# A change to a kernel

A Trainium2 kernel in Tile for eight cores. Each change is traced through the code before it is run; then its result is given, and at the end why.

## The inputs

From the reference program:

~~~python
D_MODEL = 1024
BATCH = 1
SEQ = 1024
DEPTH = 1
RET_HEADS = 4
RET_HEAD_DIM = 128
RET_WIDTH = RET_HEADS * RET_HEAD_DIM
RET_CHUNK = 128
SWA_Q_HEADS = 8
SWA_KV_HEADS = 2
SWA_HEAD_DIM = 64
SWA_WIDTH = SWA_Q_HEADS * SWA_HEAD_DIM
SWA_KV_WIDTH = SWA_KV_HEADS * SWA_HEAD_DIM
WINDOW = 128
MIX_WIDTH = RET_WIDTH + SWA_WIDTH
IN_COLS = 4 * RET_WIDTH + SWA_WIDTH + 2 * SWA_KV_WIDTH
ROPE_THETA = 10000.0
PEER_HEADS = 8
PEER_N_KEYS = 128
PEER_N_EXPERTS = PEER_N_KEYS * PEER_N_KEYS
PEER_QUERY_DIM = 256
PEER_HALF = PEER_QUERY_DIM // 2
PEER_TOPK = 16
PEER_TOKEN_BLOCK = 128
LN_EPS = 1e-5
GN_EPS = 1e-6
ALPHA = (2.0 * DEPTH) ** 0.25
BETA = (8.0 * DEPTH) ** -0.25
NEG_INF = -1e30
kernel_name = "hymba_retnet_swa_peer_deepnorm"
_drawn_inputs = setup_float32
def setup_float32(seed: int = 0) -> dict:
    key = jax.random.key(0)
    ks = jax.random.split(key, 13)
    f32 = jnp.float32
    col_scale = jnp.concatenate([
        jnp.ones((2 * RET_WIDTH,), f32),
        jnp.full((RET_WIDTH,), BETA, f32),
        jnp.ones((RET_WIDTH,), f32),
        jnp.ones((SWA_WIDTH + SWA_KV_WIDTH,), f32),
        jnp.full((SWA_KV_WIDTH,), BETA, f32),
    ])
    x = jax.random.normal(ks[0], (BATCH, SEQ, D_MODEL), f32)
    w_in = jax.random.normal(ks[1], (DEPTH, D_MODEL, IN_COLS), f32) * (D_MODEL ** -0.5) * col_scale
    ret_gn_w = 1.0 + 0.02 * jax.random.normal(ks[2], (DEPTH, RET_WIDTH), f32)
    swa_sinks = 0.5 * jax.random.normal(ks[3], (DEPTH, SWA_Q_HEADS), f32)
    w_out = jax.random.normal(ks[4], (DEPTH, MIX_WIDTH, D_MODEL), f32) * (MIX_WIDTH ** -0.5) * BETA
    ln1_w = 1.0 + 0.02 * jax.random.normal(ks[5], (DEPTH, D_MODEL), f32)
    ln1_b = 0.02 * jax.random.normal(ks[6], (DEPTH, D_MODEL), f32)
    w_pq = jax.random.normal(ks[7], (DEPTH, D_MODEL, PEER_HEADS * PEER_QUERY_DIM), f32) * (D_MODEL ** -0.5)
    peer_sub_keys = jax.random.normal(ks[8], (DEPTH, PEER_HEADS, 2, PEER_N_KEYS, PEER_HALF), f32) * (PEER_HALF ** -0.5)
    peer_u = jax.random.normal(ks[9], (DEPTH, PEER_N_EXPERTS, D_MODEL), f32) * (D_MODEL ** -0.5) * BETA
    peer_v = jax.random.normal(ks[10], (DEPTH, PEER_N_EXPERTS, D_MODEL), f32) * BETA
    ln2_w = 1.0 + 0.02 * jax.random.normal(ks[11], (DEPTH, D_MODEL), f32)
    ln2_b = 0.02 * jax.random.normal(ks[12], (DEPTH, D_MODEL), f32)
    return {"x": x, "w_in": w_in, "ret_gn_w": ret_gn_w, "swa_sinks": swa_sinks, "w_out": w_out,
            "ln1_w": ln1_w, "ln1_b": ln1_b, "w_pq": w_pq, "peer_sub_keys": peer_sub_keys,
            "peer_u": peer_u, "peer_v": peer_v, "ln2_w": ln2_w, "ln2_b": ln2_b}
def setup_float32(seed=0):
    import zlib
    import numpy as np
    out = dict(_drawn_inputs(seed))
    spreads = {}
    factors = {'ret_gn_w': 5.7, 'swa_sinks': 8.0, 'ln2_w': 2.829, 'ln2_b': 2.887}
    for name, (base, spread) in spreads.items():
        noise = np.random.default_rng([zlib.crc32(name.encode()), seed]).standard_normal(out[name].shape)
        drawn = base * np.exp(spread * noise) if base else spread * noise
        out[name] = __import__('jax').numpy.asarray(drawn.astype(out[name].dtype))
    for name, factor in factors.items():
        out[name] = (out[name] * factor).astype(out[name].dtype)
    return out
def setup_inputs():
    return {k: jnp.asarray(v).astype(jnp.bfloat16) for k, v in setup_float32(0).items()}
~~~

## The kernel

This version passes the check below.

~~~python
import numpy as np
import ml_dtypes
import concourse.bass as bass
import concourse.tile as tile
from concourse import mybir
from concourse.kernels.custom_comms.mesh import (
    tile_mesh_allgather_device,
    tile_mesh_alltoall_device,
    tile_mesh_reducescatter_device,
)
F32 = mybir.dt.float32
BF = mybir.dt.bfloat16
U32 = mybir.dt.uint32
ALU = mybir.AluOpType
ACT = mybir.ActivationFunctionType
AX = mybir.AxisListType
GROUPS = [list(range(8))]
P = 128
ALPHA = 2.0 ** 0.25
LN_EPS = 1e-5
GN_EPS = 1e-6
CORES = ("core_a", "core_b", "hbm")
PAIR_ROWS = [16 // (a + 1) for a in range(16)]
PAIR_START = [sum(PAIR_ROWS[:a]) for a in range(16)]
NPAIR = sum(PAIR_ROWS)
NS = 32
ND = P - NS
def input_shard_spec():
    return {
        "peer_v": (None, CORES, None),
    }
def _tables():
    log_g = np.log(1.0 - 2.0 ** (-5.0 - np.arange(4, dtype=np.float64)))
    t = np.arange(P, dtype=np.float64)
    def rope(pos, d):
        inv = 1.0 / (10000.0 ** (np.arange(0, d, 2, dtype=np.float64) / d))
        ang = pos[:, None] * inv[None, :]
        c, s = np.cos(ang), np.sin(ang)
        return np.concatenate([c, c], 1), np.concatenate([-s, s], 1)
    tabs, masks = [], []
    for c in range(8):
        pos = c * P + t
        cr, sr = rope(pos, 128)
        cs, ss = rope(pos, 64)
        cp, sp = rope(pos - P, 64)
        sc = 64 ** -0.5
        vs = np.exp(-(t[:, None] + 1) * log_g[None, :]) * 128 ** -0.5
        send = np.broadcast_to(np.exp(-c * P * log_g)[None, :], (P, 4))
        recv = np.broadcast_to(np.exp(c * P * log_g)[None, :], (P, 4))
        mj = np.broadcast_to((np.arange(8) < c).astype(np.float64)[None, :], (P, 8))
        eps = GN_EPS * np.exp(-2 * (t[:, None] + 1) * log_g[None, :])
        tabs.append(np.concatenate([cr, sr, cs, ss, cs * sc, ss * sc, cp, sp, vs, send, recv, mj, eps], 1))
        rel = (t[:, None] + P) - np.arange(2 * P)[None, :]
        ok = (rel >= 0) & (rel < P)
        if c == 0:
            ok = ok & (np.arange(2 * P)[None, :] >= P)
        masks.append(np.where(ok, 0.0, -1e30))
    f32 = np.stack(tabs).astype(np.float32)
    mask = np.stack(masks).astype(ml_dtypes.bfloat16)
    iota = np.broadcast_to(np.arange(P)[None, :], (P, P))
    start = np.broadcast_to(np.array(PAIR_START)[None, :], (P, 16))
    dstart = np.broadcast_to(np.diff(np.array(PAIR_START), prepend=0)[None, :], (P, 16))
    iota2 = np.repeat(iota, 2, axis=1)
    sel = np.zeros((P, P))
    sel[np.arange(P) % 8, np.arange(P)] = 1.0
    cst = np.concatenate([np.eye(P), np.triu(np.ones((P, P))), iota2, start, dstart, sel], 1).astype(ml_dtypes.bfloat16)
    avg = (np.arange(P)[:, None] // 8 == np.arange(P)[None, :] // 8) / 8.0
    return f32, mask, cst, avg.astype(np.float32)
def bc(ap, axis, n):
    shape = list(ap.shape)
    shape.insert(axis, n)
    return ap.unsqueeze(axis).to_broadcast(shape)
def kernel(tc, ins, outs):
    nc = tc.nc
    x, w_in, w_out, w_pq = ins["x"][0], ins["w_in"][0], ins["w_out"][0], ins["w_pq"][0]
    keys, pu, pv = ins["peer_sub_keys"][0], ins["peer_u"][0], ins["peer_v"][0]
    out = outs[0][0]
    f32_np, mask_np, cst_np, avg_np = _tables()
    NT = f32_np.shape[2]
    t_f32 = nc.inline_tensor(f32_np, "t_f32")
    t_mask = nc.inline_tensor(mask_np, "t_mask")
    t_cst = nc.inline_tensor(cst_np, "t_cst")
    t_avg = nc.inline_tensor(avg_np, "t_avg")
    V, S, G, T = nc.vector, nc.scalar, nc.gpsimd, nc.tensor
    import contextlib
    with contextlib.ExitStack() as es:
        cp = es.enter_context(tc.sbuf_pool(name="cp", bufs=1))
        big = es.enter_context(tc.sbuf_pool(name="big", bufs=1))
        es1 = es.enter_context(contextlib.ExitStack())
        wk = es1.enter_context(tc.sbuf_pool(name="p1", bufs=1))
        p1 = wk
        ps = es.enter_context(tc.psum_pool(name="ps", bufs=1))
        def psum(tag, shape, dt=F32, bufs=2):
            return ps.tile(shape, dt, name=tag, tag=tag, bufs=bufs)
        pid = nc.sync.partition_id()
        prev = nc.sync.snap(nc.s_max(pid - 1, 0)) if hasattr(nc, "s_max") else None
        early = big.tile([P, 8192], BF, name="early", tag="hA")
        wgrp = {}
        for nm, lo, hi in (("rk", 512, 1024), ("rv", 1024, 1536), ("sq", 2048, 2560), ("rq", 0, 512), ("rg", 1536, 2048),
                           ("skv", 2560, 2816)):
            wgrp[nm] = (p1.tile([P, 8, hi - lo], BF, name="w_" + nm, tag="w_" + nm), lo, hi)
        wv = w_in.rearrange("(k p) c -> p k c", p=P)
        def load_win(nm):
            t, lo, hi = wgrp[nm]
            for k in range(0, 8, 4 if nm == "skv" else 2):
                kk = k + (4 if nm == "skv" else 2)
                nc.sync.dma_start(out=t[:, k:kk, :], in_=wv[:, k:kk, lo:hi])
        xo = p1.tile([P, 1024], BF, name="xo")
        nc.sync.dma_start(out=xo[:], in_=x[bass.ds(pid * P, P), :])
        cst = cp.tile([P, cst_np.shape[1]], BF, name="cst")
        nc.sync.dma_start(out=cst[:], in_=t_cst[:, :])
        ident, triu, iota2 = cst[:, 0:128], cst[:, 128:256], cst[:, 256:512].rearrange("p (i u) -> p i u", u=2)
        startT, dstartT, sel = cst[:, 512:528], cst[:, 528:544], cst[0:8, 544:672]
        iota16 = iota2[:, 0:16, 0]
        load_win("rk")
        tab = p1.tile([P, NT], F32, name="tab")
        nc.sync.dma_start(out=tab[:], in_=t_f32[bass.ds(pid, 1), :, :].rearrange("o p n -> p (o n)"))
        o = 0
        def tk(n):
            nonlocal o
            o += n
            return tab[:, o - n:o]
        cr, sr, cs, ss, csq, ssq, cpv, spv = tk(128), tk(128), tk(64), tk(64), tk(64), tk(64), tk(64), tk(64)
        vs, send, recv, mj, epsr = tk(4), tk(4), tk(4), tk(8), tk(4)
        load_win("rv")
        xp = p1.tile([P, 1024], BF, name="xp", tag="xp")
        nc.sync.dma_start(out=xp[:], in_=x[bass.ds(((pid + 7) % 8) * P, P), :])
        load_win("skv")
        maskb = p1.tile([P, 256], BF, name="maskb")
        nc.sync.dma_start(out=maskb[:], in_=t_mask[bass.ds(pid, 1), :, :].rearrange("o p n -> p (o n)"))
        sink = cp.tile([P, 8], BF, name="sink")
        nc.sync.dma_start(out=sink[:], in_=ins["swa_sinks"][0:1, :].to_broadcast([P, 8]))
        load_win("sq")
        load_win("rq")
        gnw = p1.tile([P, 512], BF, name="gnw")
        nc.sync.dma_start(out=gnw[:], in_=ins["ret_gn_w"][0:1, :].to_broadcast([P, 512]))
        load_win("rg")
        wout = p1.tile([P, 8, 1024], BF, name="wout")
        wov = w_out.rearrange("(k p) c -> p k c", p=P)
        for k in (4, 5, 6, 7, 0, 1, 2, 3):
            nc.sync.dma_start(out=wout[:, k, :], in_=wov[:, k, :])
        lnc = cp.tile([8, 4, 128], BF, name="lnc")
        for i, nm in enumerate(("ln1_w", "ln1_b", "ln2_w", "ln2_b")):
            nc.sync.dma_start(out=lnc[:, i, :], in_=ins[nm][0].rearrange("(k p) -> k p", p=P))
        UT = big.tile([P, 16, 8, 128], BF, name="UT", tag="UT")
        ust = []
        for i, nm in enumerate(("rk", "rv", "sq", "rq")):
            ust.append(p1.tile([P, 4, 1024], BF, name=f"ust{i}", tag="w_" + nm))
            for j in range(4):
                nc.sync.dma_start(out=ust[i][:, j, :], in_=pu[bass.ds(pid * 2048 + (4 * i + j) * P, P), :])
        keyn = p1.tile([P, 16, 128], BF, name="keyn", tag="w_skv")
        nc.sync.dma_start(out=keyn[:], in_=keys.rearrange("h q k d -> (h q k) d").rearrange("(p r) d -> p r d", p=P))
        avg = cp.tile([P, P], F32, name="avg")
        nc.sync.dma_start(out=avg[:], in_=t_avg[:, :])
        wpq = big.tile([P, 8, 2048], BF, name="wpq", tag="R3")
        wpv = w_pq.rearrange("(k p) c -> p k c", p=P)
        wpd = []
        for i in range(4):
            for k in range(0, 8, 2):
                wpd.append(nc.sync.dma_start(out=wpq[:, k:k + 2, 512 * i:512 * (i + 1)],
                                             in_=wpv[:, k:k + 2, 512 * i:512 * (i + 1)]))
        halfn = cp.tile([P, 16], F32, name="halfn")
        G.memset(halfn[:], -0.5)
        es_m = es1.enter_context(contextlib.ExitStack())
        ET = mybir.EngineType
        es_m.enter_context(tc.manual_schedule(engines={ET.PE, ET.DVE, ET.Activation}))
        def transpose8(dst, src_ap, eng, n=8):
            tp = psum("tp", [P, n, 128], BF)
            for k in range(n):
                T.transpose(tp[:, k, :], src_ap[:, k * 128:(k + 1) * 128], ident)
            if eng is S:
                S.copy(dst, tp[:])
            else:
                V.tensor_copy(dst, tp[:])
        def ut(i, eng):
            transpose8(UT[:, i, :, :], ust[i // 4][:, i % 4, :], eng)
        xT = p1.tile([P, 8, 128], BF, name="xT")
        transpose8(xT[:], xo[:], V)
        mI = p1.tile([P, 7, 128], BF, name="mI")
        for j in range(7):
            V.tensor_scalar(mI[:, j, :], ident, mj[:, j:j + 1], None, op0=ALU.mult)
        def proj(nm, src):
            t, lo, hi = wgrp[nm]
            pj = psum("pj", [P, 512], F32, bufs=3)
            for k in range(8):
                T.matmul(pj[:, 0:hi - lo], src[:, k, :], t[:, k, :], start=(k == 0), stop=(k == 7))
            return pj
        def rope(dst, src, H, D, ct, st, add=None):
            s4 = src.rearrange("p (h d) -> p h d", h=H)
            hd = D // 2
            t1 = wk.tile([P, H, D], F32, name="rp1", tag="rp1", bufs=2)
            t2 = wk.tile([P, H, D], F32, name="rp2", tag="rp2", bufs=2)
            V.tensor_tensor(t1[:], s4, bc(ct, 1, H), op=ALU.mult)
            V.tensor_tensor(t2[:, :, 0:hd], s4[:, :, hd:D], bc(st[:, 0:hd], 1, H), op=ALU.mult)
            V.tensor_tensor(t2[:, :, hd:D], s4[:, :, 0:hd], bc(st[:, hd:D], 1, H), op=ALU.mult)
            (add or G).tensor_tensor(dst.rearrange("p (h d) -> p h d", h=H), t1[:], t2[:], op=ALU.add)
        rk = p1.tile([P, 512], BF, name="rk")
        pj = proj("rk", xT)
        rope(rk[:], pj[:], 4, 128, cr, sr)
        vn = p1.tile([P, 4, 128], BF, name="vn")
        pj = proj("rv", xT)
        V.tensor_tensor(vn[:], pj[:].rearrange("p (h d) -> p h d", h=4), bc(vs, 2, 128), op=ALU.mult)
        kvp = psum("mm", [P, 512], bufs=3)
        for h in range(4):
            T.matmul(kvp[:, h * 128:(h + 1) * 128], rk[:, h * 128:(h + 1) * 128], vn[:, h, :], start=True, stop=True)
        kvm = p1.tile([P, 512], BF, name="kvm")
        V.tensor_tensor(kvm[:].rearrange("p (h d) -> p h d", h=4), kvp[:].rearrange("p (h d) -> p h d", h=4),
                        bc(send, 2, 128), op=ALU.mult)
        kva = early[:, 0:4096].rearrange("p (a b) -> p a b", a=8)
        tile_mesh_allgather_device(tc, kva, kvm[:], "R p f -> S p R f", replica_groups=GROUPS)
        qkT = p1.tile([P, 8, 128], BF, name="qkT")
        tp = psum("tp", [P, 8, 128], BF)
        for h in range(4):
            T.transpose(tp[:, h, :], rk[:, h * 128:(h + 1) * 128], ident)
        S.copy(qkT[:, 4:8, :], tp[:, 0:4, :])
        xpT = p1.tile([P, 8, 128], BF, name="xpT")
        transpose8(xpT[:], xp[:], S)
        sk = p1.tile([P, 2, 128], BF, name="sk")
        sv = p1.tile([P, 2, 128], BF, name="sv")
        for i, (src, ct, st) in enumerate(((xpT, cpv, spv), (xT, cs, ss))):
            pj = proj("skv", src)
            rope(sk[:, i, :], pj[:, 0:128], 2, 64, ct, st)
            S.copy(sv[:, i, :], pj[:, 128:256])
        sq = p1.tile([P, 512], BF, name="sq")
        pj = proj("sq", xT)
        rope(sq[:], pj[:], 8, 64, csq, ssq, V)
        skT = p1.tile([64, 2, 256], BF, name="skT")
        tp = psum("tp", [64, 8, 128], BF)
        for kvh in range(2):
            for i in range(2):
                T.transpose(tp[:, 2 * kvh + i, :], sk[:, i, kvh * 64:(kvh + 1) * 64], ident)
        S.copy(skT[:].rearrange("p k (i t) -> p (k i) t", i=2), tp[:, 0:4, :])
        mx = cp.tile([P, 8], F32, name="mx")
        nmx = cp.tile([P, 8], F32, name="nmx")
        sm = cp.tile([P, 8], F32, name="sm")
        pT = early[:, 6144:8192].rearrange("p (a b c) -> p a b c", a=8, b=2)
        pbs = {}
        def scores(hh):
            sp = psum("mm", [P, 2, 256], bufs=3)
            for j in range(2):
                h = 2 * hh + j
                T.matmul(sp[:, j, :], sqT[:, h, :], skT[:, h // 4, :], start=True, stop=False)
                T.matmul(sp[:, j, :], ident, maskb[:], start=False, stop=True)
            c = slice(2 * hh, 2 * hh + 2)
            V.tensor_reduce(mx[:, c], sp[:], axis=AX.X, op=ALU.max)
            V.tensor_tensor(mx[:, c], mx[:, c], sink[:, c], op=ALU.max)
            V.tensor_scalar(nmx[:, c], mx[:, c], -1.0, None, op0=ALU.mult)
            pb = wk.tile([P, 2, 256], BF, name="pb", tag="pb", bufs=4)
            for j in range(2):
                h = 2 * hh + j
                S.activation(pb[:, j, :], sp[:, j, :], ACT.Exp, bias=nmx[:, h:h + 1], accum_out=sm[:, h:h + 1])
            pbs[hh] = pb
        def ptrans(hh):
            tp = psum("tp", [P, 8, 128], BF)
            for j in range(2):
                for i in range(2):
                    T.transpose(tp[:, 2 * j + i, :], pbs[hh][:, j, i * 128:(i + 1) * 128], ident)
            V.tensor_copy(pT[:, 2 * hh:2 * hh + 2, :, :].rearrange("p a b t -> p (a b) t"), tp[:, 0:4, :])
        rq = p1.tile([P, 512], BF, name="rq")
        pj = proj("rq", xT)
        sqT = p1.tile([64, 8, 128], BF, name="sqT")
        tp = psum("tp", [64, 8, 128], BF)
        for h in range(8):
            T.transpose(tp[:, h, :], sq[:, h * 64:(h + 1) * 64], ident)
        V.tensor_copy(sqT[:], tp[:])
        rope(rq[:], pj[:], 4, 128, cr, sr, V)
        for hh in range(3):
            scores(hh)
        stp = psum("pj", [P, 512], bufs=3)
        for j in range(7):
            T.matmul(stp[:], mI[:, j, :], kva[:, j, :], start=(j == 0), stop=(j == 6))
        pjg = proj("rg", xT)
        tp = psum("tp", [P, 8, 128], BF)
        for h in range(4):
            T.transpose(tp[:, h, :], rq[:, h * 128:(h + 1) * 128], ident)
        V.tensor_copy(qkT[:, 0:4, :], tp[:, 0:4, :])
        st = p1.tile([P, 4, 128], BF, name="st")
        V.tensor_tensor(st[:], stp[:].rearrange("p (h d) -> p h d", h=4), bc(recv, 2, 128), op=ALU.mult)
        scores(3)
        scp = psum("mm", [P, 4, 128], bufs=3)
        for h in range(4):
            T.matmul(scp[:, h, :], qkT[:, 4 + h, :], qkT[:, h, :], start=True, stop=True)
        scT = p1.tile([P, 4, 128], BF, name="scT")
        V.tensor_tensor(scT[:], scp[:], bc(triu, 1, 4), op=ALU.mult)
        sg = p1.tile([P, 512], F32, name="sg")
        th = wk.tile([P, 512], F32, name="th", tag="rp1", bufs=2)
        ptrans(0)
        ptrans(1)
        es8 = cp.tile([P, 8], F32, name="es8")
        V.tensor_tensor(es8[:], sink[:], mx[:], op=ALU.subtract)
        S.activation(es8[:], es8[:], ACT.Exp)
        yp = psum("mm", [P, 4, 128], bufs=3)
        for h in range(4):
            T.matmul(yp[:, h, :], scT[:, h, :], vn[:, h, :], start=True, stop=False)
            T.matmul(yp[:, h, :], qkT[:, h, :], st[:, h, :], start=False, stop=True)
        S.activation(th[:], pjg[:], ACT.Tanh, scale=0.5)
        gs = cp.tile([P, 4, 6], F32, name="gs")
        ga = cp.tile([P, 4, 2], F32, name="ga")
        grs = cp.tile([P, 4], F32, name="grs")
        for h in range(4):
            V.bn_stats(gs[:, h, :], yp[:, h, :])
        V.tensor_scalar(th[:], th[:], 1.0, 0.5, op0=ALU.add, op1=ALU.mult)
        for h in range(4):
            V.bn_aggr(ga[:, h, :], gs[:, h, :])
        V.tensor_tensor(grs[:], ga[:, :, 1], epsr, op=ALU.add)
        G.tensor_tensor(grs[:], grs[:], halfn[:, 0:4], op=ALU.pow)
        V.tensor_tensor(sg[:], th[:], pjg[:], op=ALU.mult)
        G.tensor_tensor(sg[:], sg[:], gnw[:], op=ALU.mult)
        ptrans(2)
        ptrans(3)
        V.tensor_tensor(sm[:], sm[:], es8[:], op=ALU.add)
        V.reciprocal(sm[:], sm[:])
        for i in range(2):
            ut(i, S)
        ymix = p1.tile([P, 1024], BF, name="ymix", tag="xp")
        yo = psum("mm", [P, 512], bufs=3)
        for h in range(8):
            for i in range(2):
                T.matmul(yo[:, h * 64:(h + 1) * 64], pT[:, h, i, :], sv[:, i, (h // 4) * 64:(h // 4 + 1) * 64],
                         start=(i == 0), stop=(i == 1))
        yr = wk.tile([P, 4, 128], F32, name="yr", tag="rp2", bufs=2)
        V.tensor_tensor(ymix[:, 512:1024].rearrange("p (h d) -> p h d", h=8), yo[:].rearrange("p (h d) -> p h d", h=8),
                        bc(sm[:], 2, 64), op=ALU.mult)
        for h in range(4):
            V.tensor_scalar(yr[:, h, :], yp[:, h, :], ga[:, h, 0:1], grs[:, h:h + 1], op0=ALU.subtract, op1=ALU.mult)
        V.tensor_tensor(ymix[:, 0:512], yr[:].rearrange("p h d -> p (h d)"), sg[:], op=ALU.mult)
        yT = p1.tile([P, 8, 128], BF, name="yT", tag="xpT")
        r1 = cp.tile([P, 1024], F32, name="r1")
        ls = cp.tile([P, 2, 6], F32, name="ls")
        la = cp.tile([P, 2], F32, name="la")
        lr = cp.tile([P, 1], F32, name="lr")
        lnT = cp.tile([P, 2, 8], F32, name="lnT")
        po = [psum("pj", [P, 512], F32, bufs=3) for n in range(2)]
        ut(2, S)
        for half in (1, 0):
            tp = psum("tp", [P, 4, 128], BF)
            for k in range(4):
                kk = 4 * half + k
                T.transpose(tp[:, k, :], ymix[:, kk * 128:(kk + 1) * 128], ident)
            if half:
                S.copy(yT[:, 4:8, :], tp[:])
                ut(3, S)
            else:
                V.tensor_copy(yT[:, 0:4, :], tp[:])
        for n in range(2):
            for k in (4, 5, 6, 7, 0, 1, 2, 3):
                T.matmul(po[n][:], yT[:, k, :], wout[:, k, n * 512:(n + 1) * 512], start=(k == 4), stop=(k == 3))
        for n in range(2):
            rst = V.scalar_tensor_tensor(r1[:, n * 512:(n + 1) * 512], xo[:, n * 512:(n + 1) * 512], ALPHA, po[n][:],
                                   op0=ALU.mult, op1=ALU.add)
            V.bn_stats(ls[:, n, :], r1[:, n * 512:(n + 1) * 512])
            if n == 0:
                rst0 = rst
        tp = psum("tp", [P, 8, 128], BF)
        for i in range(2):
            T.transpose(tp[:, 0, i * 8:(i + 1) * 8], lnc[:, i, :], ident[0:8, 0:8])
        S.copy(lnT[:].rearrange("p a b -> p (a b)"), tp[:, 0, 0:16])
        for i in range(4, 7):
            ut(i, S)
        V.bn_aggr(la[:], ls[:].rearrange("p a b -> p (a b)"))
        V.tensor_scalar(lr[:], la[:, 1:2], LN_EPS, None, op0=ALU.add)
        G.tensor_tensor(lr[:], lr[:], halfn[:, 0:1], op=ALU.pow)
        xn = p1.tile([P, 1024], BF, name="xn", tag="sg")
        for n in range(2):
            V.tensor_scalar(xn[:, n * 512:(n + 1) * 512], r1[:, n * 512:(n + 1) * 512], la[:, 0:1], lr[:],
                            op0=ALU.subtract, op1=ALU.mult)
        hT = cp.tile([P, 8, 128], BF, name="hT")
        tph = [psum("tp", [P, 4, 128], BF) for i in range(2)]
        for k in range(8):
            T.transpose(tph[k // 4][:, k % 4, :], xn[:, k * 128:(k + 1) * 128], ident)
        for k in range(4):
            lasth = V.tensor_scalar(hT[:, k, :], tph[0][:, k, :], lnT[:, 0, k:k + 1], lnT[:, 1, k:k + 1],
                                    op0=ALU.mult, op1=ALU.add)
            S.activation(hT[:, k + 4, :], tph[1][:, k, :], ACT.Identity, scale=lnT[:, 0, k + 4:k + 5],
                         bias=lnT[:, 1, k + 4:k + 5])
        hA = big.tile([P, 8, 1024], BF, name="hA", tag="hA")
        tile_mesh_allgather_device(tc, hA[:], hT[:].rearrange("p k t -> p (k t)"), "R p f -> S p R f", replica_groups=GROUPS)
        hA4 = hA[:].rearrange("p r (k t) -> p r k t", k=8)
        mk = cp.tile([P, 2], BF, name="mk")
        mark = G.tensor_copy(mk[0:1, 0:1], hA[0:1, 7, 1023:1024])
        for i, d in enumerate(wpd):
            if i >= 4:
                tc.add_manual_dep(d.ins, (rst0 if i < 9 else lasth if i < 11 else mark).ins.name,
                                  mybir.DependencyInfo(mybir.DependencyClass.Sync, mybir.DependencyReason.DATA),
                                  reason="leave the queues to the exchange")
        nb1 = cp.tile([P, 1], F32, name="nb1")
        V.scalar_tensor_tensor(nb1[:], la[:, 0:1], -1.0, lr[:], op0=ALU.mult, op1=ALU.mult)
        keyT = cp.tile([P, 16, 128], BF, name="keyT")
        for i in range(2):
            transpose8(keyT[:].rearrange("p q (k r) -> p r (q k)", r=16)[:, 8 * i:8 * i + 8, :],
                       keyn[:, 8 * i:8 * i + 8, :].rearrange("p a b -> p (a b)"), S if i else V)
        for i in range(7, 16):
            ut(i, S if i % 2 else V)
        es_m.close()
        es1.close()
        p2 = es.enter_context(tc.sbuf_pool(name="p2", bufs=1, reuse_waits="tile"))
        wk = p2
        qT = p2.tile([P, 16, 128], BF, name="qT", tag="ob")
        hB = p2.tile([P, 1024], BF, name="hB")
        h4 = p2.tile([P, 8, 4, NS], BF, name="h4", tag="oa")
        V.tensor_copy(h4[:], bc(hT[:, :, ND:P], 2, 4))
        transpose8(hB[:].rearrange("p (k d) -> p k d", k=8), h4[:].rearrange("p k g t -> p (k g t)"), S)
        for b in range(4):
            pj = psum("pj", [P, 4, 128], F32, bufs=3)
            for j in range(4):
                hp = 4 * b + j
                for k in range(8):
                    T.matmul(pj[:, j, :], wpq[:, k, hp * 128:(hp + 1) * 128], hT[:, k, :], start=(k == 0), stop=(k == 7))
            qcopy = S.copy(qT[:, 4 * b:4 * b + 4, :], pj[:])
        sc = p2.tile([P, 16, 128], F32, name="sc", tag="sc")
        for b in range(4):
            pj = psum("mm", [P, 4, 128], F32, bufs=3)
            for j in range(4):
                hp = 4 * b + j
                T.matmul(pj[:, j, :], qT[:, hp, :], keyT[:, hp, :], start=True, stop=True)
            S.copy(sc[:, 4 * b:4 * b + 4, :], pj[:])
        lnp = psum("mm", [P, 4, 128], bufs=3)
        T.matmul(lnp[:], sel, lnc[:], start=True, stop=True)
        lnR = cp.tile([P, 4, 128], F32, name="lnR")
        S.copy(lnR[:], lnp[:])
        rn = S.activation(r1[:], r1[:], ACT.Identity, scale=lr[:], bias=nb1[:])
        tc.add_manual_dep(rn.ins if hasattr(rn, "ins") else rn, (qcopy.ins if hasattr(qcopy, "ins") else qcopy).name,
                          mybir.DependencyInfo(mybir.DependencyClass.NoSync, mybir.DependencyReason.DATA), reason="after the exchange")
        hdram = nc.dram_tensor("hdram", [1024 * P], F32)
        nc.sync.dma_start(out=hdram[:].rearrange("(p f) -> p f", p=P), in_=r1[:])
        hres = cp.tile([P, 8, 128], F32, name="hres")
        nc.sync.dma_start(out=hres[:], in_=hdram[:].rearrange("(j q f) -> q j f", q=P, f=128))
        G.tensor_tensor(hres[:], hres[:], bc(lnR[:, 0, :], 1, 8), op=ALU.mult)
        G.tensor_tensor(hres[:], hres[:], bc(lnR[:, 1, :], 1, 8), op=ALU.add)
        G.tensor_scalar(hres[:], hres[:], ALPHA, 0.0, op0=ALU.mult, op1=ALU.add)
        Vw = big.tile([P, 16, 1024], BF, name="Vw", tag="R3")
        for i in range(4):
            nc.sync.dma_start(out=Vw[:, 4 * i:4 * i + 4, :], in_=pv.rearrange("(i p) d -> p i d", p=P)[:, 4 * i:4 * i + 4, :])
        top = p2.tile([P, 16, 16], F32, name="top")
        idx = p2.tile([P, 16, 16], U32, name="idx")
        for hp in range(16):
            w2 = wk.tile([P, 128], F32, name="w2", tag="w2", bufs=2)
            V.max(top[:, hp, 0:8], sc[:, hp, :])
            V.max_index(idx[:, hp, 0:8], top[:, hp, 0:8], sc[:, hp, :])
            V.match_replace(w2[:], top[:, hp, 0:8], sc[:, hp, :], -3.0e38)
            V.max(top[:, hp, 8:16], w2[:])
            V.max_index(idx[:, hp, 8:16], top[:, hp, 8:16], w2[:])
        top4 = top[:].rearrange("p (h q) k -> p h q k", q=2)
        s1, s2 = top4[:, :, 0, :], top4[:, :, 1, :]
        cand = p2.tile([P, 8, NPAIR], F32, name="cand")
        for a in range(5):
            n, s0 = PAIR_ROWS[a], PAIR_START[a]
            V.tensor_tensor(cand[:, :, s0:s0 + n], s2[:, :, 0:n], s1[:, :, a:a + 1].to_broadcast([P, 8, n]), op=ALU.add)
        V.tensor_tensor(cand[:, :, 36:42].rearrange("p h (a b) -> p h a b", a=3), bc(s1[:, :, 5:8], 3, 2),
                        bc(s2[:, :, 0:2], 2, 3), op=ALU.add)
        V.tensor_tensor(cand[:, :, 42:50], s1[:, :, 8:16], s2[:, :, 0:1].to_broadcast([P, 8, 8]), op=ALU.add)
        tv = p2.tile([P, 8, 16], F32, name="tv")
        posi = p2.tile([P, 8, 16], U32, name="posi")
        for h in range(8):
            w3 = wk.tile([P, NPAIR], F32, name="w3", tag="w3", bufs=2)
            V.max(tv[:, h, 0:8], cand[:, h, :])
            V.max_index(posi[:, h, 0:8], tv[:, h, 0:8], cand[:, h, :])
            V.match_replace(w3[:], tv[:, h, 0:8], cand[:, h, :], -3.0e38)
            V.max(tv[:, h, 8:16], w3[:])
            V.max_index(posi[:, h, 8:16], tv[:, h, 8:16], w3[:])
        ge = p2.tile([P, 8, 16], F32, name="ge")
        gz = p2.tile([P, 8], F32, name="gz")
        V.tensor_tensor(ge[:], tv[:], tv[:, :, 0:1].to_broadcast([P, 8, 16]), op=ALU.subtract)
        S.activation(ge[:], ge[:], ACT.Exp)
        V.tensor_reduce(gz[:], ge[:], axis=AX.X, op=ALU.add)
        V.reciprocal(gz[:], gz[:])
        gate = p2.tile([P, 128], BF, name="gate")
        V.tensor_tensor(gate[:].rearrange("p (h j) -> p h j", h=8), ge[:], bc(gz[:], 2, 16), op=ALU.mult)
        idxf = p2.tile([P, 8, 2, 16], BF, name="idxf")
        V.tensor_copy(idxf[:].rearrange("p h q k -> p (h q) k"), idx[:])
        pos = p2.tile([P, 8, 16], BF, name="pos")
        V.tensor_copy(pos[:], posi[:])
        d1 = p2.tile([P, 8, 16], BF, name="d1")
        V.tensor_copy(d1[:, :, 0:1], idxf[:, :, 0, 0:1])
        V.tensor_tensor(d1[:, :, 1:16], idxf[:, :, 0, 1:16], idxf[:, :, 0, 0:15], op=ALU.subtract)
        cmp = p2.tile([P, 8, 16, 16], BF, name="cmp", tag="ob")
        prod = p2.tile([P, 8, 16, 16], BF, name="prod", tag="oa")
        i1 = p2.tile([P, 8, 16], F32, name="i1")
        i2 = p2.tile([P, 8, 16], F32, name="i2")
        stj = p2.tile([P, 8, 16], F32, name="stj")
        cmpf = cmp[:].rearrange("p h j a -> p (h j) a")
        prodf = prod[:].rearrange("p h j a -> p (h j) a")
        posf = pos[:].rearrange("p h j -> p (h j)")
        V.tensor_tensor(cmpf, bc(posf, 2, 16), bc(startT, 1, 128), op=ALU.is_ge)
        V.tensor_tensor(prodf, cmpf, bc(dstartT, 1, 128), op=ALU.mult)
        V.tensor_reduce(stj[:], prod[:], axis=AX.X, op=ALU.add)
        bj = p2.tile([P, 8, 16], BF, name="bj")
        V.tensor_tensor(bj[:], pos[:], stj[:], op=ALU.subtract)
        V.tensor_tensor(prod[:], cmp[:], bc(d1[:], 2, 16), op=ALU.mult)
        V.tensor_reduce(i1[:], prod[:], axis=AX.X, op=ALU.add)
        V.tensor_tensor(cmpf, bc(bj[:].rearrange("p h j -> p (h j)"), 2, 16), bc(iota16, 1, 128), op=ALU.is_equal)
        V.tensor_tensor(prod[:], cmp[:], bc(idxf[:, :, 1, :], 2, 16), op=ALU.mult)
        V.tensor_reduce(i2[:], prod[:], axis=AX.X, op=ALU.add)
        ib = p2.tile([P, 2, 128], BF, name="ib")
        V.tensor_copy(ib[:, 0, :], i1[:].rearrange("p h j -> p (h j)"))
        V.tensor_copy(ib[:, 1, :], i2[:].rearrange("p h j -> p (h j)"))
        ef = p2.tile([P, 128], F32, name="ef")
        eu = p2.tile([P, 128], U32, name="eu")
        eR = p2.tile([P, NS], U32, name="eR")
        V.scalar_tensor_tensor(ef[:], i1[:].rearrange("p h j -> p (h j)"), 128.0, i2[:].rearrange("p h j -> p (h j)"),
                               op0=ALU.mult, op1=ALU.add)
        V.tensor_copy(eu[:], ef[:])
        for g in range(4):
            nc.sync.dma_start(out=eR[g * NS:(g + 1) * NS, :], in_=eu[ND:P, g * NS:(g + 1) * NS])
        uacc = p2.tile([P, NS], F32, name="uacc")
        uact = p2.tile([P, NS], BF, name="uact")
        ag = p2.tile([P, 128], BF, name="ag")
        V.memset(ag[:], 0.0)
        kT = p2.tile([P, 3, 128], BF, name="kT")
        tp = psum("tp", [P, 8, 128], BF)
        T.transpose(tp[:, 0, :], ib[:, 0, :], ident)
        T.transpose(tp[:, 1, :], ib[:, 1, :], ident)
        T.transpose(tp[:, 2, :], gate[:], ident)
        V.tensor_copy(kT[:], tp[:, 0:3, :])
        NPC = 4
        TP = P // NPC
        Wr, sends = {}, {}
        gx = p2.tile([P, 4, 1024], BF, name="gx", tag="wr3")
        gts = {}
        def gather(lo, hi):
            for i in range(lo, hi):
                if i % 8 < 4:
                    gt = p2.tile([P, 1024], BF, name="gt", tag="gt", bufs=4)[:]
                else:
                    gt = gx[:, i % 4, :]
                G.indirect_dma_start(gt, None, pu[:, :], bass.IndirectOffsetOnAxis(eR[:, i:i + 1], 0))
                gts[i] = gt
        def dots(lo, hi):
            for i in range(lo, hi):
                gt = gts[i]
                if i % 2:
                    V.tensor_tensor(gt, gt, hB[:], op=ALU.mult)
                    S.activation(gt, gt, ACT.Copy, accum_out=uacc[:, i:i + 1])
                else:
                    V.scalar_tensor_tensor(gt, gt, 1.0, hB[:], op0=ALU.mult, op1=ALU.mult,
                                           accum_out=uacc[:, i:i + 1])
        def gathered_gates():
            S.activation(uact[:], uacc[:], ACT.Gelu)
            for g in range(4):
                nc.sync.dma_start(out=ag[ND:P, g * NS:(g + 1) * NS], in_=uact[g * NS:(g + 1) * NS, :])
            V.tensor_tensor(ag[:], ag[:], gate[:], op=ALU.mult)
            tp = psum("tp", [P, 8, 128], BF)
            T.transpose(tp[:, 0, :], ag[:], ident)
            V.tensor_copy(kT[:, 2, ND:P], tp[:, 0, ND:P])
        def gate_block(c):
            wsend = wk.tile([P, 128, TP], BF, name="wsend", tag="sc")
            oa = wk.tile([P, TP // 2, 128, 2], BF, name="oa", tag="oa")
            ob = wk.tile([P, TP // 2, 128, 2], BF, name="ob", tag="ob")
            io = bc(iota2, 1, TP // 2)
            def kx(m):
                return bc(kT[:, m, c * TP:(c + 1) * TP].rearrange("p (t u) -> p t u", u=2), 2, 128)
            V.tensor_tensor(ob[:], io, kx(1), op=ALU.is_equal)
            V.tensor_tensor(oa[:], io, kx(0), op=ALU.is_equal)
            V.tensor_tensor(oa[:], oa[:], kx(2), op=ALU.mult)
            for t0 in range(0, TP, 4):
                wp = psum("mm", [P, 4, 128], F32, bufs=3)
                for u in range(4):
                    t = t0 + u
                    T.matmul(wp[:, u, :], ob[:, t // 2, :, t % 2], oa[:, t // 2, :, t % 2], start=True, stop=True)
                S.copy(wsend[:, :, t0:t0 + 4].rearrange("p i t -> p t i"), wp[:])
            sends[c] = wsend
        def send(c):
            Wr[c] = p2.tile([P, 8, 16 * TP], BF, name=f"wr{c}", tag=f"wr{c}")
            tile_mesh_alltoall_device(tc, Wr[c][:], sends[c][:].rearrange("p (s i) t -> p s (i t)", s=8), replica_groups=GROUPS)
        gG = p2.tile([P, 16, 8, ND], BF, name="gG")
        for i in range(16):
            for g in range(2):
                pj = psum("pj", [P, 512], F32, bufs=3)
                for k in range(8):
                    T.matmul(pj[:, 0:4 * ND].rearrange("p (r t) -> p r t", r=4), UT[:, i, k, :],
                             hA4[:, 4 * g:4 * g + 4, k, 0:ND], start=(k == 0), stop=(k == 7))
                S.activation(gG[:, i, 4 * g:4 * g + 4, :].rearrange("p r t -> p (r t)"), pj[:, 0:4 * ND], ACT.Gelu)
        late = big.tile([P, 8, 1024], BF, name="late", tag="hA")
        yall = big.tile([P, 8, 8, 128], BF, name="yall", tag="UT")
        ov = out.rearrange("(r j p) (c f) -> (p c) r j f", j=8, p=16, f=128)
        ams, parts, ffns, youts = {}, {}, {}, {}
        def mask(j):
            c, off = (16 * j) // TP, (16 * j) % TP
            w4 = Wr[c][:].rearrange("p r (i t) -> p i r t", i=16)[:, :, :, off:off + 16]
            am = late[:, 2 * (j % 2):2 * (j % 2) + 2, :].rearrange("p a (i r t) -> p (a i) r t", i=8, r=8)
            if 16 * j < ND:
                V.tensor_tensor(am, gG[:, :, :, 16 * j:16 * j + 16], w4, op=ALU.mult)
            else:
                V.tensor_copy(am, w4)
            ams[j] = am
        def down(j):
            part = late[:, 4 + j % 2, :]
            for n in range(2):
                op = psum("pj", [P, 512], F32, bufs=3)
                for i in range(16):
                    T.matmul(op[:], ams[j][:, i, :, :].rearrange("p r t -> p (r t)"), Vw[:, i, n * 512:(n + 1) * 512],
                             start=(i == 0), stop=(i == 15))
                S.copy(part[:, n * 512:(n + 1) * 512], op[:])
            ffns[j] = p2.tile([P, 128], BF, name="ffn", tag="ffn", bufs=3)
            tile_mesh_reducescatter_device(tc, ffns[j][:], part, "R (S p) (c f) -> S (p c) f", sizes={"f": 128},
                                           replica_groups=GROUPS)
        def norm2(j, yo_):
            z = p2.tile([P, 128], F32, name="z", tag="z", bufs=2)
            st6 = p2.tile([P, 6], F32, name="st6", tag="st6", bufs=2)
            ma = p2.tile([P, 2], F32, name="ma", tag="ma", bufs=2)
            mv = p2.tile([P, 2], F32, name="mv", tag="mv", bufs=2)
            V.tensor_tensor(z[:], hres[:, j, :], ffns[j][:], op=ALU.add)
            V.bn_stats(st6[:], z[:])
            V.bn_aggr(ma[:], st6[:])
            V.scalar_tensor_tensor(ma[:, 1:2], ma[:, 0:1], ma[:, 0:1], ma[:, 1:2], op0=ALU.mult, op1=ALU.add)
            mp = psum("tp", [P, 2], F32)
            T.matmul(mp[:], avg[:], ma[:], start=True, stop=True)
            V.tensor_copy(mv[:], mp[:])
            nv = p2.tile([P, 1], F32, name="nv", tag="nv", bufs=2)
            V.scalar_tensor_tensor(nv[:], mv[:, 0:1], mv[:, 0:1], mv[:, 1:2], op0=ALU.mult, op1=ALU.subtract)
            V.tensor_scalar(nv[:], nv[:], -1.0, LN_EPS, op0=ALU.mult, op1=ALU.add)
            G.tensor_tensor(nv[:], nv[:], halfn[:, 0:1], op=ALU.pow)
            V.tensor_scalar(z[:], z[:], mv[:, 0:1], nv[:], op0=ALU.subtract, op1=ALU.mult)
            V.tensor_tensor(z[:], z[:], lnR[:, 2, :], op=ALU.mult)
            V.tensor_tensor(yo_, z[:], lnR[:, 3, :], op=ALU.add)
        def store(js, yout):
            ya = yall[:].rearrange("p a b f -> p (a b f)")[:, js[0] * 1024:(js[-1] + 1) * 1024].rearrange("p (r x) -> p r x", r=8)
            tile_mesh_allgather_device(tc, ya, yout[:].rearrange("p j f -> p (j f)"), "R p f -> S p R f",
                                       replica_groups=GROUPS, stream="out")
            for jj, j in enumerate(js):
                nc.sync.dma_start(out=ov[:, :, j, :], in_=ya.rearrange("p r (j f) -> p r j f", f=128)[:, :, jj, :])
        with tc.manual_schedule(engines={ET.DVE, ET.Pool}):
            def dg(lo, hi):
                for i in range(lo, hi):
                    dots(i, i + 1)
                    if i + 8 < NS:
                        gather(i + 8, i + 9)
            def block(c):
                with tc.high_priority():
                    gate_block(c)
            gather(0, 8)
            block(0)
            dg(0, 4)
            send(0)
            dg(4, 8)
            block(1)
            dg(8, 12)
            send(1)
            mask(0)
            dg(12, 16)
            mask(1)
            dg(16, 20)
            block(2)
            down(0)
            dg(20, 24)
            send(2)
            down(1)
            mask(2)
            dg(24, NS)
            mask(3)
            gathered_gates()
            block(3)
            down(2)
            send(3)
            down(3)
            yout = p2.tile([P, 4, 128], BF, name="yout", tag="yout", bufs=2)
            mask(4)
            norm2(0, yout[:, 0, :])
            norm2(1, yout[:, 1, :])
            mask(5)
            norm2(2, yout[:, 2, :])
            norm2(3, yout[:, 3, :])
            store([0, 1, 2, 3], yout)
            down(4)
            mask(6)
            down(5)
            mask(7)
            down(6)
            yout = p2.tile([P, 3, 128], BF, name="yout", tag="yout", bufs=2)
            norm2(4, yout[:, 0, :])
            norm2(5, yout[:, 1, :])
            down(7)
            norm2(6, yout[:, 2, :])
            store([4, 5, 6], yout)
            yout = p2.tile([P, 1, 128], BF, name="yout", tag="yout", bufs=2)
            norm2(7, yout[:, 0, :])
            store([7], yout)
~~~

## The check

Each version is built for the chip and then run in the instruction-level simulator with its race detector on. The run must end, and the outputs must be finite and agree with the reference within bounds. A version can fail by a data race, a semaphore race, a deadlock, NaN or inf, wrong values, a read of memory that it has not written, or a refusal by the build. The simulator fills memory that was never written with NaN and refuses most reads of bytes that still belong to an earlier tile. Tile gives a tile its slot at its first write; tiles of one tag take their slots in the order in which the code first writes them, while other ready work may be reordered; a deadlock over slots is found when the kernel is built. The race detector takes semaphore waits and drains, with what follows from them, as order. Queue order serves between TensorE's matmuls and transposes, except in the row-tile case below; on another engine it does not order a compute instruction's write after an earlier compute instruction's read, whatever the distance. It also counts as data races, when nothing orders them, two engines on one PSUM bank and 32-partition quadrant, reads included; two matmuls from different row tiles of one tiling mode into one bank and quadrant; and two Pool instructions in which different Q7 cores both read or both write the same 16 partitions, the cores being counted from each operand's start partition. A wait on an engine's compute instruction covers its earlier compute instructions. Most reads of SBUF or PSUM bytes last written under another tensor's name are refused, padding included.

## Change 1, to the kernel above

~~~diff
--- before.py
+++ after.py
@@ -58,8 +58,8 @@
     f32 = np.stack(tabs).astype(np.float32)
     mask = np.stack(masks).astype(ml_dtypes.bfloat16)
     iota = np.broadcast_to(np.arange(P)[None, :], (P, P))
-    start = np.broadcast_to(np.array(PAIR_START)[None, :], (P, 16))
-    dstart = np.broadcast_to(np.diff(np.array(PAIR_START), prepend=0)[None, :], (P, 16))
+    start = np.repeat(np.broadcast_to(np.array(PAIR_START)[None, :], (P, 16)), 2, axis=1)
+    dstart = np.repeat(np.broadcast_to(np.diff(np.array(PAIR_START), prepend=0)[None, :], (P, 16)), 2, axis=1)
     iota2 = np.repeat(iota, 2, axis=1)
     sel = np.zeros((P, P))
     sel[np.arange(P) % 8, np.arange(P)] = 1.0
@@ -110,8 +110,8 @@
         cst = cp.tile([P, cst_np.shape[1]], BF, name="cst")
         nc.sync.dma_start(out=cst[:], in_=t_cst[:, :])
         ident, triu, iota2 = cst[:, 0:128], cst[:, 128:256], cst[:, 256:512].rearrange("p (i u) -> p i u", u=2)
-        startT, dstartT, sel = cst[:, 512:528], cst[:, 528:544], cst[0:8, 544:672]
-        iota16 = iota2[:, 0:16, 0]
+        startT, dstartT, sel = cst[:, 512:544], cst[:, 544:576], cst[0:8, 576:704]
+        iota16 = cst[:, 256:288]
         load_win("rk")
         tab = p1.tile([P, NT], F32, name="tab")
         nc.sync.dma_start(out=tab[:], in_=t_f32[bass.ds(pid, 1), :, :].rearrange("o p n -> p (o n)"))
@@ -466,38 +466,46 @@
         V.reciprocal(gz[:], gz[:])
         gate = p2.tile([P, 128], BF, name="gate")
         V.tensor_tensor(gate[:].rearrange("p (h j) -> p h j", h=8), ge[:], bc(gz[:], 2, 16), op=ALU.mult)
-        idxf = p2.tile([P, 8, 2, 16], BF, name="idxf")
-        V.tensor_copy(idxf[:].rearrange("p h q k -> p (h q) k"), idx[:])
-        pos = p2.tile([P, 8, 16], BF, name="pos")
-        V.tensor_copy(pos[:], posi[:])
-        d1 = p2.tile([P, 8, 16], BF, name="d1")
-        V.tensor_copy(d1[:, :, 0:1], idxf[:, :, 0, 0:1])
-        V.tensor_tensor(d1[:, :, 1:16], idxf[:, :, 0, 1:16], idxf[:, :, 0, 0:15], op=ALU.subtract)
-        cmp = p2.tile([P, 8, 16, 16], BF, name="cmp", tag="ob")
-        prod = p2.tile([P, 8, 16, 16], BF, name="prod", tag="oa")
-        i1 = p2.tile([P, 8, 16], F32, name="i1")
-        i2 = p2.tile([P, 8, 16], F32, name="i2")
-        stj = p2.tile([P, 8, 16], F32, name="stj")
-        cmpf = cmp[:].rearrange("p h j a -> p (h j) a")
-        prodf = prod[:].rearrange("p h j a -> p (h j) a")
-        posf = pos[:].rearrange("p h j -> p (h j)")
-        V.tensor_tensor(cmpf, bc(posf, 2, 16), bc(startT, 1, 128), op=ALU.is_ge)
-        V.tensor_tensor(prodf, cmpf, bc(dstartT, 1, 128), op=ALU.mult)
-        V.tensor_reduce(stj[:], prod[:], axis=AX.X, op=ALU.add)
-        bj = p2.tile([P, 8, 16], BF, name="bj")
+        idx2 = p2.tile([P, 16, 16, 2], BF, name="idx2")
+        V.tensor_copy(idx2[:], bc(idx[:], 3, 2))
+        idx2h = idx2[:].rearrange("p (h q) a u -> p h q (a u)", q=2)
+        pos = p2.tile([P, 128], BF, name="pos")
+        V.tensor_copy(pos[:], posi[:].rearrange("p h j -> p (h j)"))
+        d1 = p2.tile([P, 8, 32], BF, name="d1")
+        V.tensor_copy(d1[:, :, 0:2], idx2h[:, :, 0, 0:2])
+        V.tensor_tensor(d1[:, :, 2:32], idx2h[:, :, 0, 2:32], idx2h[:, :, 0, 0:30], op=ALU.subtract)
+        cmpt = p2.tile([P, 4096], BF, name="cmpt", tag="ob")
+        cmp = cmpt[:, 0:2048].rearrange("p (m a u) -> p m a u", a=16, u=2)
+        prod = p2.tile([P, 64, 16, 2], BF, name="prod", tag="oa")
+        ib = p2.tile([P, 2, 128], BF, name="ib")
+        stj = p2.tile([P, 128], BF, name="stj")
+        tr = [cmpt[:, 4096 - 256 * n:4096 - 128 * n].rearrange("p (m a u) -> p m a u", a=n, u=2) for n in (8, 4, 2)]
+        cmpf = cmp.rearrange("p m a u -> p m (a u)")
+        cmph = cmp.rearrange("p (h m) a u -> p h m (a u)", h=8)
+        prodf = prod[:].rearrange("p m a u -> p m (a u)")
+        prodh = prod[:].rearrange("p (h m) a u -> p h m (a u)", h=8)
+        def pairs(ap):
+            return bc(ap.rearrange("p (m u) -> p m u", u=2), 2, 16)
+        def total(dst):
+            src = prod[:]
+            for t in tr:
+                V.tensor_tensor(t, src[:, :, 0::2, :], src[:, :, 1::2, :], op=ALU.add)
+                src = t
+            V.tensor_tensor(dst.rearrange("p (m u) -> p m u", u=2), src[:, :, 0, :], src[:, :, 1, :], op=ALU.add)
+        V.tensor_tensor(cmp, pairs(pos[:]), bc(startT.rearrange("p (a u) -> p a u", u=2), 1, 64), op=ALU.is_ge)
+        V.tensor_tensor(prodf, cmpf, bc(dstartT, 1, 64), op=ALU.mult)
+        total(stj[:])
+        bj = p2.tile([P, 128], BF, name="bj")
         V.tensor_tensor(bj[:], pos[:], stj[:], op=ALU.subtract)
-        V.tensor_tensor(prod[:], cmp[:], bc(d1[:], 2, 16), op=ALU.mult)
-        V.tensor_reduce(i1[:], prod[:], axis=AX.X, op=ALU.add)
-        V.tensor_tensor(cmpf, bc(bj[:].rearrange("p h j -> p (h j)"), 2, 16), bc(iota16, 1, 128), op=ALU.is_equal)
-        V.tensor_tensor(prod[:], cmp[:], bc(idxf[:, :, 1, :], 2, 16), op=ALU.mult)
-        V.tensor_reduce(i2[:], prod[:], axis=AX.X, op=ALU.add)
-        ib = p2.tile([P, 2, 128], BF, name="ib")
-        V.tensor_copy(ib[:, 0, :], i1[:].rearrange("p h j -> p (h j)"))
-        V.tensor_copy(ib[:, 1, :], i2[:].rearrange("p h j -> p (h j)"))
+        V.tensor_tensor(prodh, cmph, bc(d1[:], 2, 8), op=ALU.mult)
+        total(ib[:, 0, :])
+        V.tensor_tensor(cmp, pairs(bj[:]), bc(iota16.rearrange("p (a u) -> p a u", u=2), 1, 64), op=ALU.is_equal)
+        V.tensor_tensor(prodh, cmph, bc(idx2h[:, :, 1, :], 2, 8), op=ALU.mult)
+        total(ib[:, 1, :])
         ef = p2.tile([P, 128], F32, name="ef")
         eu = p2.tile([P, 128], U32, name="eu")
         eR = p2.tile([P, NS], U32, name="eR")
-        V.scalar_tensor_tensor(ef[:], i1[:].rearrange("p h j -> p (h j)"), 128.0, i2[:].rearrange("p h j -> p (h j)"),
+        V.scalar_tensor_tensor(ef[:], ib[:, 0, :], 128.0, ib[:, 1, :],
                                op0=ALU.mult, op1=ALU.add)
         V.tensor_copy(eu[:], ef[:])
         for g in range(4):
@@ -528,7 +536,7 @@
         def dots(lo, hi):
             for i in range(lo, hi):
                 gt = gts[i]
-                if i % 2:
+                if i % 2 and i < 16:
                     V.tensor_tensor(gt, gt, hB[:], op=ALU.mult)
                     S.activation(gt, gt, ACT.Copy, accum_out=uacc[:, i:i + 1])
                 else:
@@ -584,14 +592,14 @@
                 V.tensor_copy(am, w4)
             ams[j] = am
         def down(j):
-            part = late[:, 4 + j % 2, :]
+            part = late[:, 4 + j % 4, :]
             for n in range(2):
                 op = psum("pj", [P, 512], F32, bufs=3)
                 for i in range(16):
                     T.matmul(op[:], ams[j][:, i, :, :].rearrange("p r t -> p (r t)"), Vw[:, i, n * 512:(n + 1) * 512],
                              start=(i == 0), stop=(i == 15))
                 S.copy(part[:, n * 512:(n + 1) * 512], op[:])
-            ffns[j] = p2.tile([P, 128], BF, name="ffn", tag="ffn", bufs=3)
+            ffns[j] = p2.tile([P, 128], BF, name="ffn", tag="ffn", bufs=5)
             tile_mesh_reducescatter_device(tc, ffns[j][:], part, "R (S p) (c f) -> S (p c) f", sizes={"f": 128},
                                            replica_groups=GROUPS)
         def norm2(j, yo_):
@@ -634,44 +642,41 @@
             send(0)
             dg(4, 8)
             block(1)
+            mask(0)
             dg(8, 12)
             send(1)
-            mask(0)
-            dg(12, 16)
             mask(1)
-            dg(16, 20)
+            dg(12, 20)
             block(2)
             down(0)
             dg(20, 24)
             send(2)
+            mask(2)
             down(1)
-            mask(2)
             dg(24, NS)
             mask(3)
+            down(2)
             gathered_gates()
+            mask(4)
             block(3)
-            down(2)
+            down(3)
+            mask(5)
             send(3)
-            down(3)
-            yout = p2.tile([P, 4, 128], BF, name="yout", tag="yout", bufs=2)
-            mask(4)
-            norm2(0, yout[:, 0, :])
-            norm2(1, yout[:, 1, :])
-            mask(5)
-            norm2(2, yout[:, 2, :])
-            norm2(3, yout[:, 3, :])
-            store([0, 1, 2, 3], yout)
+            youts = [p2.tile([P, n, 128], BF, name=f"yout{i}", tag=f"yout{i}") for i, n in enumerate((4, 3, 1))]
             down(4)
+            norm2(0, youts[0][:, 0, :])
+            norm2(1, youts[0][:, 1, :])
             mask(6)
             down(5)
+            norm2(2, youts[0][:, 2, :])
+            norm2(3, youts[0][:, 3, :])
             mask(7)
+            store([0, 1, 2, 3], youts[0])
             down(6)
-            yout = p2.tile([P, 3, 128], BF, name="yout", tag="yout", bufs=2)
-            norm2(4, yout[:, 0, :])
-            norm2(5, yout[:, 1, :])
+            norm2(4, youts[1][:, 0, :])
+            norm2(5, youts[1][:, 1, :])
             down(7)
-            norm2(6, yout[:, 2, :])
-            store([4, 5, 6], yout)
-            yout = p2.tile([P, 1, 128], BF, name="yout", tag="yout", bufs=2)
-            norm2(7, yout[:, 0, :])
-            store([7], yout)
+            norm2(6, youts[1][:, 2, :])
+            store([4, 5, 6], youts[1])
+            norm2(7, youts[2][:, 0, :])
+            store([7], youts[2])
~~~

### Trace

1. Hunks in order.
 - `_tables`: `start` and `dstart` grow from 16 to 32 columns, so `cst` grows from 672 to 704.
 - `cst` views: `startT`, `dstartT`, `sel` and `iota16` get new columns.
 - Index decode: `idxf`, `i1`, `i2` go; `idx2`, `cmpt` (tag "ob") and a tree of adds appear; `prod` (tag "oa"), `stj`, `d1`, `bj`, `ib` change shape, dtype or place.
 - `dots`: odd rows from 16 on take the fused Vector form.
 - `down`: `part` rotates over four rows of `late`; tag "ffn" has five slots.
 - Schedule: masks, downs, norms and stores move; `yout` becomes three tags.

2. Do the constant columns line up? The widths are 128, 128, 256, 32, 32, 128, which sum to 704. The offsets are 512 for `start`, 544 for `dstart` and 576 for `sel`; the views `cst[:, 512:544]`, `cst[:, 544:576]`, `cst[0:8, 576:704]` match. `iota16 = cst[:, 256:288]` takes 0,0,1,1,...,15,15 from the repeated iota. `cst[:]` is loaded whole by one DMA before any use.

3. Space. `cst` adds 64 B. `idx2` is 1024 B against 512; `d1` 512 against 256; `i1` and `i2` free 1024; `stj` falls from 512 to 256. Two more "ffn" slots add 512 B. The three youts hold 1024 + 768 + 256 = 2048 B, equal to two slots of 1024. `cmpt` is 4096 bf16 = 8192 B, exactly the size of the gate block's `ob` (16·128·2·2 B), so tag "ob" does not grow. The sum is 64 + 512 + 256 − 1024 − 256 + 512 = +64 B. That growth is small.

4. Do the tree regions overlap? For n = 8 the slice is 2048:3072, 1024 elements = 64·8·2. For n = 4 it is 3072:3584, 512 = 64·4·2. For n = 2 it is 3584:3840, 256 = 64·2·2. `cmp` owns 0:2048. All are disjoint, so `cmp` survives the first `total`, as well as the second. Each level is written in full before the next reads it, and all bytes read belong to `cmpt`.

5. Shapes. `pairs(pos[:])` is [P,64,2] widened at axis 2 to [P,64,16,2], equal to `cmp`. `startT` as (a u) gives [P,16,2], widened to [P,64,16,2]. `prodf` and `cmpf` are [P,64,32], and so is `bc(dstartT, 1, 64)`. `prodh` and `cmph` are [P,8,8,32]; `bc(d1[:], 2, 8)` is the same. In `total`, `src[:, :, 0::2, :]` is [P,64,8,2] on the first trip, then 4, then 2; the last add takes a = 0 and a = 1 into [P,64,2]. Every operand has at most three free dimensions, all operands are in SBUF and start at partition 0, so the two-input quadrant hazard that the Trainium skill describes for the Vector engine does not arise.

6. Is the element mapping preserved? Flat slot j_flat = 16h + j = 2m + u, with m = 8h + j//2. `(h m)` with h = 8 splits 64 that way, so head h meets `d1[:, h, :]`. `idx2` holds each index twice, and `idx2h` takes q = 0 or 1 from hp = 2h + q. `d1[2:32] = idx2h[2:32] - idx2h[0:30]` is the difference by one a for both u. `d1[0:2]` is the first index. The result lands at `ib` flat 2m + u, the order that `gate` uses.

7. Does bf16 in the tree lose integers? The skill page on VectorE gives fp32 computation; only stores round, and bf16 holds integers up to 256 exactly. `stj` sums the differences of the starts, so it is at most 49. For `d1` the mask is a prefix of a, so each partial sum is a telescoped difference of two indices, or an index, within ±127. Take a prefix of length 5: pairs give idx[1], idx[3]−idx[1], idx[4]−idx[3], then idx[3], idx[4]−idx[3], then idx[4]. The `i2` tree has one non-zero term, at most 127. Every level is exact. `ef` is 128·i1 + i2 in F32, at most 16383, then cast to `eu`. The adds are elementwise, with no reduction into bf16.

8. Tag order. "ob" is first written by `qT`, then `cmpt`, then the `ob` of block 0; "oa" by `h4`, `prod`, `oa`. Each predecessor's reads are earlier in the code: `qT` by the score matmuls, `h4` by the transposes into `hB`. No slot cycle appears.

9. `dots`. For i = 17, the Vector instruction reads `gt` and `hB[:]` and writes `gt` and `uacc[:, 17:18]`, the same form that even rows use. All 32 columns of `uacc` are still written: odd 1 to 15 by ScalarE, the others by VectorE. Where i + 8 < NS, `gather(i + 8)` is traced behind `dots(i, i + 1)`, and in `gx` the buffer of row i is taken over by row i + 8. Tile puts the waits on these accesses.

10. `late` rows. Masks use rows 0 to 3; `part = late[:, 4 + j % 4, :]` uses 4 to 7 of eight. Part j = 4 reuses row 4 after the reduce-scatter of j = 0, traced much earlier. In bounds, and disjoint from the masks.

11. Is a mask buffer overwritten before its reader is traced? Buffers go by j % 2. `mask(2)` follows `down(0)`; `mask(3)` follows `down(1)`; `mask(4)` follows `down(2)`; `mask(5)` follows `down(3)`; `mask(6)` follows `down(4)`; `mask(7)` follows `down(5)`. Each `down(j)` also follows its `mask(j)`. Correct pairing throughout.

12. Is `Wr` available? `mask(j)` reads `Wr[j // 2]`. `mask(0)` now sits after `block(1)`, and `send(0)` is earlier. `mask(1)` uses 0; masks 2 and 3 use 1, sent before; masks 4 and 5 use 2, sent before `mask(2)`; masks 6 and 7 use 3, after `send(3)`. No Python key is missing.

13. Can the fixed Vector and Pool orders close a cycle? `mask(0)`, first write of `late`, waits for the `gG` matmuls to leave `hA`, for `gG`, and for the first exchange; none needs a later Vector instruction, since `wsend` of block 0 precedes it. `mask(4)` stands before block 3 and waits for `down(2)`, fed by `mask(2)`, and for `send(2)`, fed by block 2. `mask(5)` waits for `down(3)`, fed by `mask(3)`. `send(3)` needs block 3, earlier on Vector. All these edges point backwards in the code. The helpers' instructions are left out.

14. "ffn" slots. `down(5)` takes the slot of `ffns[0]`; `norm2(0)` is traced before it. `down(6)` takes that of 1 and `down(7)` that of 2, both normed earlier. The Pool `pow` of `norm2(0)` follows the exchange of `down(4)`, whose input comes from `mask(4)`, an earlier Vector instruction. No cycle.

15. Outputs. `youts[0]` gets four columns from `norm2(0..3)` before its store; `youts[1]` gets three from 4, 5, 6; `youts[2]` gets one from 7. Each slice is written whole before the allgather reads it. The regions of `yall` for [0..3], [4,5,6], [7] are unchanged.

16. PSUM. Tags tp, pj and mm keep 2 + 3 + 3 = 8 banks. In code order, `gathered_gates` still takes its "tp" tile before any `norm2`. The gates for tokens 96 to 127 are written into `kT` before `block(3)` reads them.

17. Weighing: no fault was found. The riskiest new access is the reuse of `cmpt` for both `cmp` and the tree, closed by `4096 - 256 * n:4096 - 128 * n`, which stays above 2048. The next is `mask(4)` ahead of `block(3)`, closed by `down(2)` standing before it. What remains open is the collective helpers' unseen instructions in the new order. The forecast is a pass.

Verdict before the run: it passes the check (chance of passing: 86 in 100).

### Result

The version passed the check.

## Why change 1 passed

A near version deadlocked:

~~~text
concourse.bass_interp.DeadlockException: Deadlock detected!
Tile ffn_2152 (needed by I-2154, InstRemoteDMABroadcastHostgenTriggerAnt from custom_comms/mesh.py::135) is waiting for a slot of tag 'ffn' (without tag= or offset=, a tile's tag is its name) of pool 'p2' (bufs=3); all of that tag's slots are held by ffn_1939, ffn_2055, ffn_2098.
If the tiles on a line above must be live at the same time, raise bufs= for their tag or give some of them another tag.
Core 0, ins I-2155, InstRegisterAlu from custom_comms/mesh.py::135 deadlocked waiting for instruction I-2154, InstRemoteDMABroadcastHostgenTriggerAnt from custom_comms/mesh.py::135 to start in instruction I-2155
[cut]
~~~

From that version to this one:

~~~diff
--- before.py
+++ after.py
@@ -600,5 +600,5 @@
                              start=(i == 0), stop=(i == 15))
                 S.copy(part[:, n * 512:(n + 1) * 512], op[:])
-            ffns[j] = p2.tile([P, 128], BF, name="ffn", tag="ffn", bufs=3)
+            ffns[j] = p2.tile([P, 128], BF, name="ffn", tag="ffn", bufs=5)
             tile_mesh_reducescatter_device(tc, ffns[j][:], part, "R (S p) (c f) -> S (p c) f", sizes={"f": 128},
                                            replica_groups=GROUPS)
@@ -656,8 +656,8 @@
             dg(24, NS)
             mask(3)
+            down(2)
             gathered_gates()
             mask(4)
             block(3)
-            down(2)
             down(3)
             mask(5)
~~~

The code decides: on an engine in `tc.manual_schedule(engines={ET.DVE, ET.Pool})`, an instruction must not wait for a slot that only later work behind it frees.

The tightest place is `down(4)`. Its reduce-scatter stands on Pool before the `pow` of `norm2(0)`. On Vector, that norm's final `V.tensor_scalar(z[:], ...)` waits for this `pow`, and the add of `norm2(1)` comes after it. With `bufs=5`, `ffns[4]` takes the fifth, unused slot. Later, `down(5)`, `down(6)` and `down(7)` take the slots of `ffns[0]`, `ffns[1]` and `ffns[2]`, whose adds are all written earlier.

With `bufs=3`, `ffns[3]` can take the slot of `ffns[0]`, but `ffns[4]` needs that of `ffns[1]`. The `norm2(1)` add freeing it stands behind `pow`, and `pow` behind the exchange: a cycle. The message gives tag, `bufs=3` and three holders. That ffn_2152 is `ffns[4]` is likely: the gap of 116 ids from ffn_1939 to ffn_2055 fits `block(3)`, and 43 to ffn_2098 fits adjacent downs.

The near version also wrote `mask(4)` before `down(2)`, overwriting rows 0 and 1 of `late` that `down(2)` reads. Wrong values would follow (not run). Here `down(2)` stands first.

On a chip. No chip run of this version is shown, and a pass in the simulator leaves that open.

The trace in hindsight. The forecast was right. Step 14 decided it: it sets the `pow` of `norm2(0)` behind the exchange of `down(4)` and checks the slots of `down(5)` to `down(7)`. It never states that `ffns[4]` takes the free fifth slot, the point that breaks the cycle. Step 11 rightly closes `mask(4)` after `down(2)`.

Step 4 is false in "all bytes read belong to `cmpt`": the first level of `total` reads `prod[:]`, tag "oa". The disjoint regions it computes are right.

Step 17 ranks `cmpt` as riskiest; the near version failed at tag "ffn", which step 17 does not name. Step 13 rests partly on the left-out helpers, as it says; the pass settles that doubt for the simulator.

To carry over. When consumers are moved later in a manual schedule, check for each reused slot whether the read that frees it waits, through another ordered engine, on work behind the instruction that needs the slot. Check also that each rotating buffer's reader is written before its next overwrite.
